# A change to a kernel

A Trainium2 kernel in raw Bass. Each change is traced through the code before it is run; then its result is given, and at the end why.

## The inputs

From the reference program:

~~~python
D_MODEL = 2048
BATCH = 1
SEQ = 512
DEPTH = 1
CHUNK = 64
D_MIX = D_MODEL
ATTN_WIDTH = D_MIX // 2
SSD_WIDTH = D_MIX - ATTN_WIDTH
ATTN_HEAD_DIM = 128
ATTN_Q_HEADS = ATTN_WIDTH // ATTN_HEAD_DIM
ATTN_KV_HEADS = 2
ROPE_THETA = 500000.0
ROPE_PARTIAL_DIV = 4
IDX_HEADS = 16
IDX_HEAD_DIM = 64
IDX_TOPK_MAX = 256
Q_BLOCK = 128
SSD_HEAD_DIM = 64
SSD_HEADS = SSD_WIDTH // SSD_HEAD_DIM
SSD_GROUPS = 4
SSD_HEADS_PER_GROUP = SSD_HEADS // SSD_GROUPS
SSD_STATE = 128
SSD_CONV = 4
SSD_CHUNK = CHUNK
SSD_XBC_WIDTH = SSD_WIDTH + 2 * SSD_GROUPS * SSD_STATE
DEEPNORM_ALPHA = (2.0 * DEPTH) ** 0.25
DEEPNORM_BETA = (8.0 * DEPTH) ** -0.25
LN_EPS = 1e-5
RMS_EPS = 1e-5
IN_WIDTHS = (
    ATTN_Q_HEADS * ATTN_HEAD_DIM,
    ATTN_KV_HEADS * ATTN_HEAD_DIM,
    ATTN_KV_HEADS * ATTN_HEAD_DIM,
    ATTN_WIDTH,
    IDX_HEADS * IDX_HEAD_DIM,
    IDX_HEAD_DIM,
    IDX_HEADS,
    SSD_WIDTH,
    SSD_XBC_WIDTH,
    SSD_HEADS,
)
IN_TOTAL = sum(IN_WIDTHS)
VALUE_COL = 2
def setup_inputs(seed=0):
    out = dict(first_inputs(seed))
    for name, value in second_inputs(seed + 1).items():
        if name != "x":
            out[name + "_2"] = value
    return out
def setup_inputs(seed=0):
    import zlib
    import numpy as np
    out = dict(_drawn_inputs(seed))
    spreads = {}
    factors = {'conv_b': 7.585,
     'ln_b': 3.834,
     'norm1_g_2': 5.291,
     'gm_norm_g_2': 8.0,
     'gm_bs_2': 4.269,
     'q_norm_g_2': 8.0,
     'k_norm_g_2': 8.0,
     'out_norm_g_2': 6.091,
     'norm2_g_2': 4.954,
     'b_group_2': 8.0,
     'b_route_2': 8.0}
    for name, (base, spread) in spreads.items():
        noise = np.random.default_rng([zlib.crc32(name.encode()), seed]).standard_normal(out[name].shape)
        drawn = base * np.exp(spread * noise) if base else spread * noise
        out[name] = __import__('jax').numpy.asarray(drawn.astype(out[name].dtype))
    for name, factor in factors.items():
        out[name] = (out[name] * factor).astype(out[name].dtype)
    return out
~~~

## The kernel

This version passes the check below. Parts that the changes do not touch are left out, as marked.

~~~python
import concourse.bass as bass
from concourse import mybir
from contextlib import ExitStack
import numpy as np
F32 = mybir.dt.float32
I32 = mybir.dt.int32
ALU = mybir.AluOpType
ACT = mybir.ActivationFunctionType
AX = mybir.AxisListType
P = 128
S = 512
D = 2048
TT = S // P
KD = D // P
# ... lines 15 to 26 left out
ALPHA = 2.0 ** 0.25
# ... lines 28 to 30 left out
C_Q, C_K, C_ZA, C_QI, C_KI, C_Z, C_XBC, C_DT = 0, 1024, 1536, 2560, 3584, 3664, 4688, 6736
def host_constants():
# ... lines 33 to 64 left out
    at, cols, out = 0, {}, []
# ... lines 66 to 74 left out
        self.eng, self.own, self.n, self.last, self.counts = eng, own, 0, None, {}
    def do(self, ins, sem=None, value=None):
        if sem is None:
            self.n += 1
            ins.then_inc(self.own, 1)
            self.last = (self.own, self.n)
        else:
            if value is None:
                value = self.counts[sem.name] = self.counts.get(sem.name, 0) + 1
            ins.then_inc(sem, 1)
            self.last = (sem, value)
    def settle(self):
        self.eng.wait_ge(*self.last)
def program(nc, a, out):
    ctx = ExitStack()
    with ctx:
# ... lines 91 to 93 left out
        def sem(name):
            if name not in sems:
                sems[name] = ctx.enter_context(nc.semaphore(name))
            return sems[name]
        RX = sb("RX", [P, 8192])
        RH = sb("RH", [P, 8192])
        RM = sb("RM", [P, 8192])
        RW = sb("RW", [P, 8192])
        RA = sb("RA", [P, 10240])
# ... lines 103 to 107 left out
        X = RX[:, :].rearrange("p (k t) -> p k t", k=KD)
        H = RH[:, :].rearrange("p (t d) -> p t d", t=TT)
        Hx = RH[:, :].rearrange("p (t q k) -> p t k q", t=TT, k=KD)
        M = RM[:, :].rearrange("p (k t) -> p k t", k=KD)
# ... lines 112 to 116 left out
        bfm = RH[:, 4096:6144].rearrange("p (g t) -> p g t", g=SG)
        cfm = RH[:, 6144:8192].rearrange("p (g t) -> p g t", g=SG)
# ... lines 119 to 125 stand in the diff
        Dm = RA[:, 7168:8192].rearrange("p (s r l) -> p s r l", s=2, r=SR)
        Mt = [RA[:, b:b + 512].rearrange("p (r l) -> p r l", r=SR) for b in (8192, 8704, 9344)]
        sqj = RA[:, 9984:10240]
        Z = RM[:, 0:4096].rearrange("p (t e) -> p t e", t=TT)
# ... lines 130 to 140 left out
        RT = RA[:, 6656:7680].rearrange("p (s n) -> p s n", s=2)
# ... lines 142 to 187 left out
        SM = sb("SM", [P, TT, 96])
# ... lines 189 to 214 left out
        ccol = sb("ccol", [P, KD])
        csil = ccol
# ... lines 217 to 223 left out
        bst = SM[:, 0, :].rearrange("p (t c s) -> p t c s", t=TT, c=4)
# ... lines 225 to 231 left out
        L = RA[:, 6144:6288].rearrange("p (t e) -> p t e", t=TT)
        L2 = RA[:, 7200:7344].rearrange("p (t e) -> p t e", t=TT)
        r4 = RA[:, 7168:7184].rearrange("p (t g) -> p t g", g=4)
        oh = RA[:, 7184:7200].rearrange("p (t g) -> p t g", g=4)
        gm1 = sb("gm1", [P, TT])
# ... lines 237 to 242 left out
        e1v = sb("e1v", [P, TT])
        e2v = sb("e2v", [P, TT])
# ... lines 245 to 283 left out
        chunks = [("xbc", w_in, C_XBC + 512 * i, 512, 16, False) for i in range(4)]
# ... lines 285 to 289 left out
        chunks += [("za", w_in, C_ZA + 512 * i, 512, 16, False) for i in range(2)]
        chunks += [("out", w_out, 512 * i, 512, 16, True) for i in range(4)]
        chunks += [(k, w_in2, c, 512, 16, True) for k, c in (("q2", 1024), ("k2", 1536), ("v2", 2048), ("va", 512), ("ua", 0))]
        chunks += [("out2", w_out2, 512 * i, 512, 8, True) for i in range(4)]
# ... lines 294 to 300 stand in the diff
            return [(h, n) for h in range(kk // 8) for n in range(1 if kind == "small" else 2)]
        def releases(c):
            return [(1, 1), (0, 1), (0, 0), (1, 0)] if c in FAST else quarters(c)
        loads, load_of, release_of = [], {}, {}
        landed = [0, 0, 0, 0]
        slots_in_turn = [0, 1, 2, 3]
        for c, ch in enumerate(chunks):
            for q in quarters(c):
                s = slots_in_turn[len(loads)]
                landed[s] += 32 if ch[0] in ("small", "out2") else 16
                load_of[c, q] = (s, landed[s])
                loads.append((c, q))
            for q in releases(c):
# ... lines 314 to 319 stand in the diff
        def plan(key, b):
            use[key] = (b, times[b])
            times[b] += 1
# ... lines 323 to 326 left out
        def posts(c):
            kind = chunks[c][0]
            i = c - first[kind]
            if kind == "xbc":
                return [("T", c, j) for j in range(4)] if i < 3 else []
# ... lines 332 to 340 stand in the diff
        def at_step(t):
            return Z_AT + t // KD, t % KD
# ... lines 343 to 372 left out
        for kt in range(KD):
            plan_aux(("xT", kt))
        plan_aux("pack")
        def plan_inside(c):
            for kt in range(KD):
# ... lines 378 to 429 left out
                if t in TURN_AT:
                    plan(("PT", *TURN_AT[t]), 6)
                if t in LOGITS_AT:
                    for r in range(2):
# ... lines 434 to 441 stand in the diff
                if c > stage[0] and c != IX_AT and c - 1 not in POST_AT.values():
# ... lines 443 to 451 left out
            if n == 1:
                plan("LT", 7)
                for tt in range(TT):
                    for q in range(2):
                        plan(("hS", tt, q), 4 + (2 * tt + q) % 3)
                for x in range(2):
                    plan(("LTT", x), 4 + x)
# ... lines 459 to 464 stand in the diff
            b, n = use[key]
            eng.wait_ge(bank_full[b], n + 1)
            return ps[b]
        def freed(key):
            b, n = use[key]
            return bank_free[b], n + 1
        small_landed = sem("small_landed")
        x_landed = sem("x_landed")
        slot_free = sem("slot_free")
        w_landed = [sem(f"w_landed{i}") for i in range(4)]
# ... lines 475 to 481 stand in the diff
        STREAM = [e for e in range(NE) if not KEPT <= e < KEPT + TWINS]
# ... lines 483 to 492 left out
        OVER_PIECES = ((12, 13, 14, 15, 16, 17), (0, 1, 2, 3, 4, 5), (6, 7, 8, 9, 10, 11), (12, 13, 14, 15, 16, 17))
        OVER_FREED = (0, -1, 0, 1)
        OVER_READ = 20
        piece_landed = [sem(f"piece{s}") for s in range(14)] + w_landed
# ... lines 497 to 502 left out
        def _(sp):
# ... lines 504 to 540 left out
            for c, q in loads:
                kind, w, col, width, kk, _ = chunks[c]
                h, half = q
                s, _ = load_of[c, q]
# ... lines 545 to 553 left out
                elif kind == "out2":
                    for part in range(2):
                        at = 4 * (1 - part)
                        sp.dma_start(W[:, s, 4 * part:4 * part + 4, :], rows[:, at:at + 4, col + 256 * half:col + 256 * half + 256]).then_inc(w_landed[s], 16)
                else:
                    at = 8 * (1 - h) if kind == "out" else 8 * h
# ... lines 560 to 610 left out
            with sp.Fori(0, NOVER // 4) as i:
                with sp.If(i * 4 < over):
                    for w in range(4):
                        u = w % 2
                        e = sp.value_load(blki[0:1, bass.ds(i * 4 + w, 1)], min_val=0, max_val=NE - 1)
                        at = OVER_PIECES[w]
                        sp.wait_ge(sem("half_up"), i * 4 + (NST + OVER_FREED[w]))
                        sp.dma_start(pieces[at[GATE0]], wgv[0][e]).then_inc(piece_landed[at[GATE0]], 16)
                        sp.dma_start(pieces[at[UP0]], wuv[0][e]).then_inc(piece_landed[at[UP0]], 16)
                        sp.wait_ge(sem("up_done"), i * 4 + (NST + OVER_FREED[w]))
                        sp.dma_start(pieces[at[GATE1]], wgv[1][e]).then_inc(piece_landed[at[GATE1]], 16)
                        sp.dma_start(pieces[at[UP1]], wuv[1][e]).then_inc(piece_landed[at[UP1]], 16)
                        sp.wait_ge(sem("down_done"), i * 4 + (NST + OVER_FREED[w]))
                        sp.dma_start(pieces[at[DOWN0]], wdv[0][e]).then_inc(piece_landed[at[DOWN0]], 16)
                        sp.dma_start(pieces[at[DOWN1]], wdv[1][e]).then_inc(piece_landed[at[DOWN1]], 16)
        @block.gpsimd
        def _(pool):
            st = Steps(pool, sem("pool_done"))
            wm = a["w_mod_2"].rearrange("(p k) n -> p k n", k=KD)
            def heads(x):
# ... lines 631 to 640 stand in the diff
                if s in GROUP_AT:
                    for c in GROUP_AT[s]:
# ... lines 643 to 659 left out
            for h in range(2):
                part = slice(1024 * h, 1024 * h + 1024)
                pool.dma_start(WR[:, 8 * h:8 * h + 8, 0:4], a["w_group_2"][0, part].rearrange("(q j) n -> q j n", j=8)).then_inc(sem("router_landed"), 16)
                pool.dma_start(WR[:, 8 * h:8 * h + 8, 4:36], a["w_route_2"][0, part].rearrange("(q j) n -> q j n", j=8)).then_inc(sem("router_landed"), 16)
            xn2_rows = xn2_d.rearrange("t (h d) -> (t h) d", h=2)
            out_rows = out[0].rearrange("t (h d) -> (t h) d", h=2)
            def gather(w, index):
                pool.indirect_dma_start(out=xg[w], out_offset=None, in_=xn2_rows, in_offset=bass.IndirectOffsetOnAxis(ap=index, axis=0),
                                        bounds_check=2 * S - 1, oob_is_err=False).then_inc(sem(f"xg_landed{w}"), 16)
# ... lines 669 to 710 left out
        def _(pe):
            def claim(key):
                b, n = use[key]
                if n:
                    pe.wait_ge(bank_free[b], n)
                return ps[b]
            def full(ins, key):
                ins.then_inc(bank_full[use[key][0]], 1)
                last[0] = (bank_full[use[key][0]], use[key][1] + 1)
            last = [None]
# ... lines 721 to 805 left out
            def beside(c, kt):
# ... lines 807 to 865 left out
            def project(c):
                kind, w, col, width, kk, token_major = chunks[c]
                act = {"out": M, "out2": yT}.get(kind, X)
                banks = []
                for kt in range(kk):
# ... lines 871 to 873 left out
                        pe.wait_ge(sem("attended"), 8)
                    if c == first["out2"]:
                        pe.wait_ge(*freed(("yT", kt)))
                    if k == 0:
                        for q in quarters(c):
                            if q[0] == h:
                                s, count = load_of[c, q]
                                pe.wait_ge(w_landed[s], count)
                    if c == 0:
                        pe.wait_ge(*freed(("xT", kt)))
                    for j in range(4):
# ... lines 885 to 887 left out
                        if kind == "small":
                            ins = nc.tensor.matmul(banks[j][:, 0:width], act[:, ka, j * P:(j + 1) * P], quarter(c, (h, 0))[:, k, 0:width],
                                                   start=kt == 0, stop=kt == kk - 1)
                            if k == 7 and j == 3 and kt < kk - 1:
                                ins.then_inc(slot_free, 1)
                        elif token_major:
                            for n in range(2):
                                ins = nc.tensor.matmul(banks[j][:, 256 * n:256 * n + 256], act[:, ka, j * P:(j + 1) * P], quarter(c, (h, n))[:, k, :],
                                                       start=kt == 0 and n == 0, stop=kt == kk - 1, skip_group_check=True)
                                if k == 7 and j == 3 and (n == 0 or kt < kk - 1):
                                    ins.then_inc(slot_free, 1)
                        else:
                            ins = nc.tensor.matmul(banks[j][:, :], quarter(c, (h, j // 2))[:, k, (j % 2) * P:(j % 2 + 1) * P], act[:, kt, :],
                                                   start=kt == 0, stop=kt == kk - 1)
                            if k == 7 and j % 2 and kt < kk - 1:
                                ins.then_inc(slot_free, 1)
                        if kt == kk - 1:
                            full(ins, key)
                            if j == 3:
                                pe.wait_ge(*last[0])
                                pe.sem_inc(slot_free, 1 if token_major else 2)
# ... lines 909 to 914 stand in the diff
                for j in range(4):
                    bk = claim(("P", c, j))
# ... lines 917 to 919 left out
                    for kt in range(kk):
                        ka = (kt + 8) % KD if c == LAST_OUT else kt
                        h, k = divmod(kt, 8)
                        for n in range(2):
                            if j == 0 and k == 0:
                                s, count = load_of[c, (h, n)]
                                pe.wait_ge(w_landed[s], count)
                            ins = nc.tensor.matmul(bk[:, 256 * n:256 * n + 256], act[:, ka, j * P:(j + 1) * P], quarter(c, (h, n))[:, k, :],
                                                   start=kt == 0 and n == 0, stop=kt == kk - 1, skip_group_check=True)
                            if j == 3 and k == 7 and (n == 0 or kt < kk - 1):
                                ins.then_inc(slot_free, 1)
                    full(ins, ("P", c, j))
                    if j == 3:
                        pe.wait_ge(*last[0])
                        pe.sem_inc(slot_free, 1)
# ... lines 935 to 954 left out
            def route_rows(tt):
# ... lines 956 to 958 left out
                for j in range(8):
                    lo = 64 * (j % 2)
                    ins = nc.tensor.matmul(bk[lo:lo + 36, tt * P:(tt + 1) * P], WR[:, 8 + j, :], XS[tt % 2][:, j, :], start=False, stop=tt == 3 and j >= 6,
                                           skip_group_check=True)
# ... lines 963 to 977 left out
            def post(c):
                kind = chunks[c][0]
                i = c - first[kind]
                for key in posts(c):
# ... lines 982 to 989 left out
                    else:
                        pe.wait_ge(sem("rope_ready"), c - first["qi"] + 1)
# ... lines 992 to 1006 left out
            def stage(n):
                for c in STAGES[n]:
                    if c == LAST_OUT:
                        project_tiles(c, {2: (0,), 3: (1, 2)})
                    elif c == LAST2:
                        project_tiles(c, {})
                    elif c == FIRST_IN:
# ... lines 1014 to 1019 stand in the diff
                        pe.wait_ge(small_landed, 16 * N_SMALL)
# ... lines 1021 to 1047 left out
            nc.tensor.matmul(bk[:, 0:P], C["before"], EM.rearrange("p t e -> p (t e)"), start=True, stop=False, skip_group_check=True)
# ... lines 1049 to 1116 left out
            with pe.Fori(0, NOVER // 4) as i:
                with pe.If(i * 4 < over):
                    for w in range(4):
                        u = w % 2
                        at = OVER_PIECES[w]
# ... lines 1122 to 1138 left out
        def _(act):
            st = Steps(act, sem("act_done"))
            def fn(dst, src, func, s=None, v=None, **kw):
                st.do(nc.scalar.activation(dst, src, func, **kw), s, v)
            for tt in range(TT):
                act.dma_start(H[:, tt, :], a["x"][0, tt * P:(tt + 1) * P, :]).then_inc(x_landed, 16)
# ... lines 1145 to 1152 stand in the diff
                for key in posts(c):
                    j = key[2]
                    bk = filled(act, key)
                    if kind == "xbc":
                        src = bk[:, :].rearrange("p (t e) -> p t e", t=TT)
                        dst = xs[:, :, (4 * i + j) * P:(4 * i + j + 1) * P] if i < 2 else btm[:, :, j * P:(j + 1) * P]
# ... lines 1159 to 1167 left out
            def work(c):
                kind = chunks[c][0]
                i = c - first[kind]
                for j in range(4):
                    key = ("P", c, j)
                    if kind == "xbc":
                        if j == 0 and c > 0:
                            take_post(c - 1)
# ... lines 1176 to 1181 stand in the diff
                        fn(SM[:, j, :], filled(act, key)[:, 0:96], ACT.Copy, *freed(key))
                    elif kind in ("q", "kv", "qi"):
                        bk = filled(act, key)
                        if kind == "kv":
                            fn(V[:, j, :], bk[:, 256:512], ACT.Copy)
                        fn(T[:, j, :], bk[:, :], ACT.Copy, *freed(key))
                    elif kind == "za":
                        if i:
                            act.wait_ge(sem("attended"), j + 1)
                        fn(ZA[j], filled(act, key)[:, :], ACT.Silu, *freed(key))
                    elif kind in ("va", "ua"):
                        fn((VA if kind == "va" else UA)[:, j, :], filled(act, key)[:, :], ACT.Gelu, *freed(key))
                    elif kind in ("q2", "k2"):
                        fn(T2[:, j, :], filled(act, key)[:, :], ACT.Copy, *freed(key))
                        if j == 3:
                            for tt in range(TT):
                                act.wait_ge(*freed(("P", c, tt)))
                                fn(SQ[:, tt, :], T2[:, tt, :], ACT.Square)
                    elif kind == "out2":
                        if i == 2 and j == 0:
                            for k in range(1, 8, 2):
                                fn(XP[:, k, :], filled(act, ("hR", k))[:, :], ACT.Copy, *freed(("hR", k)))
                        square_part(i, j)
                    elif kind == "v2":
                        fn(V2[:, j, :], filled(act, key)[:, :], ACT.Copy, *freed(key))
                if kind in ("small", "q", "kv", "qi", "va", "q2", "k2", "ua"):
                    st.settle()
                    act.sem_inc(sem("copied"), 1)
                if kind in ("q2", "k2"):
                    act.wait_ge(sem("mean_ready"), ("q2", "k2").index(kind) + 1)
                    fn(rs[:, 0:16], rs[:, 0:16], ACT.Sqrt, sem("root_ready"))
# ... lines 1213 to 1364 left out
            def stage(n):
                for c in STAGES[n]:
# ... lines 1367 to 1384 left out
                    if c == SB_AT + 1:
# ... lines 1386 to 1392 left out
                        take_head(3)
# ... lines 1394 to 1403 stand in the diff
                        if (c, kt) in FRONT_AT:
# ... lines 1405 to 1428 left out
                    if c == IX_AT:
                        st.settle()
                        act.sem_inc(sem("index_turned"), 1)
# ... lines 1432 to 1441 left out
            act.wait_ge(sem("attended"), 8)
# ... lines 1443 to 1449 left out
            def square_row(tt):
# ... lines 1451 to 1454 left out
                fn(XR[tt], H[:, tt, :], ACT.Square, sem("squares_done"), accum_out=ss[:, tt:tt + 1])
            def normal_row(tt):
# ... lines 1457 to 1459 left out
                fn(XR[tt], H[:, tt, :], ACT.Copy, sem("xn_tile"), scale=ss[:, 8 + tt:9 + tt])
# ... lines 1461 to 1476 left out
            take_hidden(2)
# ... lines 1478 to 1487 stand in the diff
                nc.scalar.activation(SGt[u], ps[3][:, 0:256].rearrange("p (m x s) -> p m x s", m=2, x=2)[:, :, 0, :], ACT.Silu).then_inc(sem("silu_gate"), 1)
# ... lines 1489 to 1508 left out
            act.sem_inc(sem("scattered"), 1)
            act.wait_ge(sem("out_stored"), 16 * TT)
        @block.vector
        def _(dve):
            v = nc.vector
            st = Steps(dve, sem("dve_done"))
            def tt_(dst, x, y, op, s=None, n=None):
                st.do(v.tensor_tensor(dst, x, y, op), s, n)
# ... lines 1517 to 1521 left out
            def stt(dst, x, sc, y, op0, op1, s=None, n=None):
                st.do(v.scalar_tensor_tensor(out=dst, in0=x, scalar=sc, in1=y, op0=op0, op1=op1), s, n)
            def per(x, shape):
                return x.unsqueeze(len(x.shape)).to_broadcast(shape)
            mod_step = [0]
            def mod_steps(n):
                for _ in range(n):
                    s = mod_step[0]
                    vec, kt = divmod(s, KD)
                    dve.wait_ge(mod_landed[s % 2], 16 * (s // 2 + 1))
                    if kt == 0:
                        if s:
                            filled(dve, ("mod", vec - 1))
                        ts(macc, mring[:, s % 2, :], csil[:, kt:kt + 1], None, ALU.mult, s=mod_used)
                    else:
                        st.settle()
                        stt(macc, mring[:, s % 2, :], csil[:, kt:kt + 1], macc, ALU.mult, ALU.add, s=mod_used)
                    mod_step[0] += 1
                    if kt == KD - 1:
                        st.settle()
                        dve.sem_inc(mod_ready, 1)
# ... lines 1543 to 1610 left out
            def shift_row(tt):
# ... lines 1612 to 1617 left out
                stt(mv[:, tt, 0:1], mv[:, tt, 0:1], -1.0, rs[:, tt:tt + 1], ALU.mult, ALU.mult, s=sem("shift_ready"))
# ... lines 1619 to 1627 left out
            def take_hidden(tt):
                for q in (0, 1):
                    key = ("hT", tt, q)
                    bk = filled(dve, key)
                    for k in range(4):
# ... lines 1633 to 1638 stand in the diff
                    part = H[:, tt, 1536:2048]
                    stt(part, part, ALPHA, filled(dve, key)[:, :], ALU.mult, ALU.add, *freed(key))
                    dve.wait_ge(*st.last)
                    st.do(v.bn_stats(bst[:, tt, 3, :], part))
# ... lines 1643 to 1657 left out
                take_hidden(3)
                bk = filled(dve, "wsT")
# ... lines 1660 to 1671 stand in the diff
                    n = heads * 2 * half
                    A = RT[:, 0, 0:n].rearrange("p (h d) -> p h d", h=heads)
# ... lines 1674 to 1682 left out
            def inv_mean(dst, src, n, eps, s):
                ts(dst, src, 1.0 / n, eps, ALU.mult, ALU.add)
                st.settle()
                st.do(v.reciprocal(dst, dst), s)
            def work(c):
                kind = chunks[c][0]
# ... lines 1689 to 1697 stand in the diff
                        y = CV[:, j % 2, :]
                        ts(y, bk[:, :], pack[:, 48 + e:49 + e], pack[:, 64 + e:65 + e], ALU.mult, ALU.add)
# ... lines 1700 to 1703 left out
                        dve.sem_inc(sem("conv_done"), 1)
                elif kind == "small":
# ... lines 1706 to 1712 left out
                    dve.sem_inc(sem("ki_ready"), 1)
                elif kind in ("q", "kv", "qi"):
                    dve.wait_ge(sem("copied"), c - first["qi"] + 2)
# ... lines 1716 to 1721 left out
                    dve.sem_inc(sem("rope_ready"), 1)
                elif kind == "out":
                    if i == 0:
                        dve.wait_ge(x_landed, 32 * TT)
                    for tt in range(TT):
                        key = ("P", c, tt)
                        part = H[:, tt, i * 512:(i + 1) * 512]
# ... lines 1729 to 1751 left out
            def add_part(c, tt):
# ... lines 1753 to 1756 left out
                part = H[:, tt, cols]
# ... lines 1758 to 1878 left out
                    tt_(M[:, 4 * g + j, :], M[:, 4 * g + j, :], ZA[j], ALU.mult, sem("attended"))
# ... lines 1880 to 1903 left out
            def softplus(h):
# ... lines 1905 to 1907 left out
                for j in range(4):
                    part = tri(SPall, j)[:, 0:P]
# ... lines 1910 to 1940 left out
            def gate_spatial():
# ... lines 1942 to 1962 left out
                dve.sem_inc(sem("spatial_ready"), 1)
            def stage(n):
                for c in STAGES[n]:
# ... lines 1966 to 1978 left out
                    if c == SB_AT + 1:
# ... lines 1980 to 1984 left out
                        take_values(3)
# ... lines 1986 to 1991 stand in the diff
                        if 0 <= c - ZA_AT < 2:
# ... lines 1993 to 1999 stand in the diff
                    for kt in range(KD):
                        if (c, kt) in FRONT_AT:
# ... lines 2002 to 2009 left out
                            if i < SSD_MODSTEPS:
                                mod_steps(1)
# ... lines 2012 to 2017 stand in the diff
                        index_sums()
                    if c == LAST_OUT:
                        out_last(c)
                    elif c == LAST2:
# ... lines 2022 to 2037 left out
            st.settle()
            gl = L[:, :, 0:4]
# ... lines 2040 to 2046 stand in the diff
                tt_(onehot, onehot, rank, ALU.mult)
                st.settle()
                st.do(v.tensor_reduce(scratch_max, onehot, AX.X, ALU.max))
                st.settle()
# ... lines 2051 to 2057 stand in the diff
            for g in range(NG):
                tt_(el3[:, :, g, :], L[:, :, 4 + 8 * g:12 + 8 * g], oh[:, :, g:g + 1].to_broadcast([P, TT, 8]), ALU.mult)
# ... lines 2060 to 2066 left out
            stt(el[:, :, :], o1[:, :, :], OUT_OF_REACH, el[:, :, :], ALU.mult, ALU.add)
            st.settle()
            st.do(v.tensor_reduce(e2v[:, :], el[:, :, :], AX.X, ALU.max))
# ... lines 2070 to 2076 stand in the diff
            st.settle()
            tt_(EM[:, :, :], E1[:, :, :], E2[:, :, :], ALU.add, sem("choice_ready"))
# ... lines 2079 to 2090 left out
            tt_(spots, rank_[:, :].unsqueeze(2).unsqueeze(2).to_broadcast([P, 8, 2, BLK]), spot_no, ALU.is_equal, sem("first_onehots"))
# ... lines 2092 to 2148 left out
            def take_turned(w, taken):
                for n in range(2):
                    part = slice(4 * n, 4 * n + 4)
                    ins = v.tensor_tensor(xmul[:, part], ps[n][:, :].rearrange("p (j h s) -> p j h s", j=4, h=2),
# ... lines 2153 to 2155 left out
                v.tensor_tensor(xgT[w], xmul, per(by_chunk(MV[:, 3, :]), [P, 8, 2, BLK]), ALU.add).then_inc(sem("xt_ready"), 1)
# ... lines 2157 to 2159 left out
            def take_y(u, weight):
                for n in range(2):
                    part = slice(n * 512, (n + 1) * 512)
                    ins = v.scalar_tensor_tensor(out=yb[u][:, part], in0=ps[4 + n][:, :], scalar=weight, in1=gate2[:, part], op0=ALU.mult, op1=ALU.mult)
# ... lines 2164 to 2171 left out
            stt(blk[:, :], full64[:, :], 1.0, blk[:, :], ALU.min, ALU.mult)
            st.settle()
            tt_(blk[:, :], blk[:, :], dot[:, 0], ALU.add)
# ... lines 2175 to 2181 stand in the diff
            st.do(v.reciprocal(wa, wa))
# ... lines 2183 to 2191 left out
            dve.sem_inc(sem("onehots_ready"), 1)
# ... lines 2193 to 2198 left out
            dve.sem_inc(sem("order_known"), 1)
# ... lines 2200 to 2266 left out
~~~

## The check

Each version is built for the chip and then run in the instruction-level simulator with its race detector on. The run must end, and the outputs must be finite and agree with the reference within bounds. A version can fail by a data race, a semaphore race, a deadlock, NaN or inf, wrong values, a read of memory that it has not written, or a refusal by the build. The simulator fills memory that was never written with NaN and refuses most reads of bytes that still belong to an earlier tile.

## Change 1, to the kernel above

~~~diff
--- before.py
+++ after.py
@@ -119,7 +119,10 @@
         btm = RA[:, 0:2048].rearrange("p (t e) -> p t e", t=TT)
         SL = RA[:, 2048:4096].rearrange("p (s t) -> p s t", s=4)
         CV = RA[:, 4096:5120].rearrange("p (s t) -> p s t", s=2)
-        RAW = RA[:, 5120:7168].rearrange("p (s t) -> p s t", s=4)
+        RAWS = [RA[:, b:b + 2048].rearrange("p (s t) -> p s t", s=4) for b in (5120, 7168)]
+        sums_x = [RM[:, 2048 * n:2048 * n + 2048].rearrange("p (k t) -> p k t", k=8) for n in range(4)]
+        sums_out = [RX[:, 2048 * n:2048 * n + 2048].rearrange("p (k t) -> p k t", k=8) for n in range(4)]
+        out_parts = [RA[:, 4096 + 512 * n:4608 + 512 * n].rearrange("p (t e) -> p t e", t=2) for n in range(3)]
         xdt = RA[:, 2048:4096].rearrange("p (s e) -> p s e", s=2)
         xdd = RA[:, 4096:6144].rearrange("p (s e) -> p s e", s=2)
         Hst = RA[:, 6144:7168]
@@ -294,7 +297,7 @@
         first = {}
         for n, ch in enumerate(chunks):
             first.setdefault(ch[0], n)
-        FAST_X, FAST_OUT = [], []
+        FAST_X, FAST_OUT = [1, 2, 3], [first["out"] + 1, first["out"] + 2]
         FAST = FAST_X + FAST_OUT
         def quarters(c):
             kind, kk = chunks[c][0], chunks[c][4]
@@ -314,6 +317,15 @@
                 release_of[c, q] = len(slots_in_turn) - 3
                 slots_in_turn.append(load_of[c, q][0])
         last_release = [max(release_of[x] for x in loads if load_of[x][0] == s) for s in range(4)]
+        SEVEN = (("M1", "A11", (0, 0), 0), ("M5", "S1", (0, 1), 1), ("M2", "A12", (1, 0), 0), ("M3", "S4", (1, 1), 1),
+                 ("M6", "S2", (0, 1), 2), ("M7", "S3", (0, 0), 3), ("M4", "A22", (1, 0), 0))
+        def left(c, name):
+            act, sums = (M, sums_out) if c in FAST_OUT else (X, sums_x)
+            if name[0] == "S":
+                return sums[int(name[1]) - 1]
+            tokens, h = int(name[1]) - 1, int(name[2]) - 1
+            at = 8 * (1 - h) if c in FAST_OUT else 8 * h
+            return act[:, at:at + 8, 256 * tokens:256 * tokens + 256]
         def quarter(c, q):
             return W[:, load_of[c, q][0], :, :]
         use, times = {}, [0] * 8
@@ -332,9 +344,10 @@
             if kind in ("q", "qi", "q2", "k2"):
                 return [("T", c, j) for j in range(4)]
             return []
-        MODSUM_AT = {(2, 10): 0, (5, 2): 1, (9, 4): 2, (13, 4): 3, (15, 4): 4}
+        MODSUM_AT = {(3, 6): 0, (8, 4): 1, (10, 4): 2, (13, 4): 3, (15, 4): 4}
         MODSUM = {18: 5}
-        MODSTEPS = {0: 8, 1: 8, 2: 8, 3: 8, 8: 8, 11: 8, 14: 10, 15: 8, 16: 8}
+        MODSTEPS = {1: 4, 2: 6, 3: 4, 8: 4, 9: 12, 11: 8, 14: 10}
+        EARLY_MODSTEPS, GATED_MODSTEPS = 6, 4
         SSD_MODSTEPS = 8
         Z_AT = first["z"]
         SSD_FIRST = 8
@@ -434,8 +447,12 @@
                         plan(("S", LOGITS_AT[t], r), 4 + r)
         for n, stage in enumerate(STAGES):
             for c in stage:
-                for j in range(4):
-                    plan(("P", c, j), j)
+                if c in FAST:
+                    for name, _, _, b in SEVEN:
+                        plan(("P", c, name), (b + 2 * (FAST.index(c) % 2)) % 4)
+                else:
+                    for j in range(4):
+                        plan(("P", c, j), j)
                 plan_inside(c)
                 if c in MODSUM:
                     plan_aux(("mod", MODSUM[c]))
@@ -459,6 +476,9 @@
                 plan("rank", 6)
                 plan("slots0", 5)
                 plan("slots", 6)
+        LEFT_ORDER = ("S1", "S2", "S4", "S3")
+        def left_sums(c, name):
+            return 4 * (c in FAST_OUT) + LEFT_ORDER.index(name) + 1
         bank_full = [sem(f"bank_full{i}") for i in range(8)]
         bank_free = [sem(f"bank_free{i}") for i in range(8)]
         def filled(eng, key):
@@ -475,7 +495,6 @@
         mod_landed = [sem("mod_landed0"), sem("mod_landed1")]
         mod_used = sem("mod_used")
         mod_ready = sem("mod_ready")
-        xT_dve, xT_act = sem("xT_dve"), sem("xT_act")
         SMALL = []
         N_SMALL = 23
         LAST_OUT, FIRST_IN = first["out"] + 3, first["q2"]
@@ -631,10 +650,11 @@
                 return x.rearrange("p (h e) -> p h e", e=64)
             def per_head(x):
                 return x.unsqueeze(2).to_broadcast([P, 16, 64])
-            GROUP_AT = {34: (0, 1), 37: (2,), 41: (3,)}
+            before_z = EARLY_MODSTEPS + sum(MODSTEPS.get(c, 0) for c in range(Z_AT))
+            GROUP_AT = {before_z + 2: (0, 1), before_z + 5: (2,), before_z + 9: (3,)}
             for s in range(6 * KD):
                 v, kt = divmod(s, KD)
-                if s == 34:
+                if s == before_z + 2:
                     pool.wait_ge(small_landed, 16 * N_SMALL)
                     pool.wait_ge(sem("dtA_ready"), 1)
                     pool.wait_ge(sem("cum_exp"), 1)
@@ -909,6 +929,35 @@
                     if c == 0 and kt + 4 < kk:
                         turn_x(kt + 4)
                     beside(c, kt)
+            def project_seven(c):
+                token_major = chunks[c][5]
+                kt = 0
+                for n, (name, factor, q, _) in enumerate(SEVEN):
+                    a = left(c, factor)
+                    b = quarter(c, q)
+                    bk = claim(("P", c, name))
+                    if factor[0] == "S":
+                        pe.wait_ge(sem("left_sums"), left_sums(c, factor))
+                    if name in ("M1", "M2", "M3"):
+                        s, count = load_of[c, q]
+                        pe.wait_ge(w_landed[s], count)
+                    elif name in ("M5", "M6", "M7"):
+                        pe.wait_ge(sem("right_sums"), 3 * FAST.index(c) + ("M5", "M6", "M7").index(name) + 1)
+                    for k in range(8):
+                        for j in range(2):
+                            part, tile = slice(256 * j, 256 * j + 256), slice(j * P, j * P + P)
+                            x, y = (a[:, k, tile], b[:, k, :]) if token_major else (b[:, k, tile], a[:, k, :])
+                            ins = nc.tensor.matmul(bk[:, part], x, y, start=name not in ("M2", "M3") and k + j == 0, stop=k == 7, skip_group_check=True)
+                            if k + j == 0 and name in ("M6", "M7", "M4"):
+                                ins.then_inc(slot_free, 1)
+                            if k == 7 and j == 1:
+                                full(ins, ("P", c, name))
+                                if name == "M4":
+                                    pe.wait_ge(*last[0])
+                                    pe.sem_inc(slot_free, 1)
+                            if (16 * n + 2 * k + j + 1) % 7 == 0:
+                                beside(c, kt)
+                                kt += 1
             def project_tiles(c, between):
                 act = {"out": M, "out2": yT}.get(chunks[c][0], X)
                 kk = chunks[c][4]
@@ -1014,6 +1063,8 @@
                         project_tiles(c, {0: (3,)})
                         pe.wait_ge(sem("late_landed"), 32)
                         transposes("wsT", [WS[:, g, :] for g in range(4)])
+                    elif c in FAST:
+                        project_seven(c)
                     else:
                         project(c)
                     if c == 0:
@@ -1145,8 +1196,16 @@
             for kt in range(1, KD, 2):
                 bk = filled(act, ("xT", kt))
                 fn(X[:, kt, :], bk[:, :], ACT.Copy, *freed(("xT", kt)))
-            act.wait_ge(small_landed, 16 * N_SMALL)
-            fn(csil[:, :], ccol[:, :], ACT.Silu, sem("csil_ready"))
+                if kt == 7:
+                    act.wait_ge(small_landed, 16 * N_SMALL)
+                    fn(csil[:, :], ccol[:, :], ACT.Silu, sem("csil_ready"))
+            def pair(bk):
+                return bk[:, :].rearrange("p (t n) -> p t n", t=2)
+            def copy_product(c, name, dst):
+                key = ("P", c, name)
+                fn(dst, pair(filled(act, key)), ACT.Copy, *freed(key))
+            def raw(c, tokens, columns):
+                return RAWS[c % 2][:, 2 * columns:2 * columns + 2, 256 * tokens:256 * tokens + 256]
             def take_post(c):
                 kind = chunks[c][0]
                 i = c - first[kind]
@@ -1176,6 +1235,10 @@
                         act.wait_ge(sem("conv_done"), 4 * i + j + 1)
                         dst = SL[:, j, :] if i < 2 else (bfm if i == 2 else cfm)[:, j, :]
                         fn(dst, CV[:, j % 2, :], ACT.Silu, sem("silu_done"))
+                        if c + 1 in FAST and j == 1:
+                            copy_product(c + 1, "M1", raw(c + 1, 0, 1))
+                        if c + 1 in FAST and j == 3:
+                            copy_product(c + 1, "M5", raw(c + 1, 1, 1))
                     elif kind == "z":
                         fn(Z[:, j, i * 512:(i + 1) * 512], filled(act, key)[:, :], ACT.Silu, *freed(key))
                     elif kind == "small":
@@ -1394,10 +1457,17 @@
                         work(c)
                         gated2()
                         continue
-                    if chunks[c][0] == "xbc":
+                    if chunks[c][0] == "xbc" and c in FAST:
+                        copy_product(c, "M2", raw(c, 0, 0))
+                    elif chunks[c][0] == "xbc":
                         for j in range(4):
                             key = ("P", c, j)
-                            fn(RAW[:, j, :], filled(act, key)[:, :], ACT.Copy, *freed(key))
+                            fn(RAWS[c % 2][:, j, :], filled(act, key)[:, :], ACT.Copy, *freed(key))
+                    if c in FAST_OUT:
+                        if FAST_OUT.index(c):
+                            act.wait_ge(*freed(("P", c - 1, "M4")))
+                        copy_product(c, "M1", out_parts[0])
+                        copy_product(c, "M5", out_parts[1])
                     if c == Z_AT:
                         ssd_first()
                     for kt in range(KD):
@@ -1478,10 +1548,10 @@
             normal_row(3)
             take_hidden(3)
             stage(1)
-            act.wait_ge(sem("group_in"), 1)
-            fn(r4[:, :, :], r4[:, :, :], ACT.Exp, sem("group_exp"))
-            act.wait_ge(sem("pair_in"), 1)
-            fn(e2v[:, :], e2v[:, :], ACT.Exp, sem("pair_exp"))
+            act.wait_ge(sem("gates_in"), 1)
+            fn(r4[:, :, :], r4[:, :, :], ACT.Exp, sem("gates_exp"))
+            act.wait_ge(sem("gates_in"), 2)
+            fn(e2v[:, :], e2v[:, :], ACT.Exp, sem("gates_exp"))
             def copy_gu(u):
                 nc.scalar.activation(GUs[u], ps[2][:, 0:256], ACT.Copy).then_inc(sem("gu_copied"), 1)
             def silu_gate(u):
@@ -1633,6 +1703,77 @@
                         kt = 4 * q + k
                         ts(X[:, kt, tt * P:(tt + 1) * P], bk[:, k * P:(k + 1) * P], G1[:, kt:kt + 1], MV[:, 0, kt:kt + 1], ALU.mult, ALU.add,
                            *(freed(key) if k == 3 else (None, None)))
+            def pair(bk):
+                return bk[:, :].rearrange("p (t n) -> p t n", t=2)
+            def product(c, name):
+                return pair(filled(dve, ("P", c, name)))
+            def sum_left(c):
+                A = {x: left(c, x) for x in ("A11", "A12", "A21", "A22", "S1", "S2", "S3", "S4")}
+                tt_(A["S1"], A["A21"], A["A22"], ALU.add, sem("left_sums"))
+                dve.wait_ge(*st.last)
+                tt_(A["S2"], A["S1"], A["A11"], ALU.subtract, sem("left_sums"))
+                dve.wait_ge(*st.last)
+                tt_(A["S4"], A["A12"], A["S2"], ALU.subtract, sem("left_sums"))
+                tt_(A["S3"], A["A11"], A["A21"], ALU.subtract, sem("left_sums"))
+            def first_sum(c):
+                for q in ((0, 0), (0, 1)):
+                    s, count = load_of[c, q]
+                    dve.wait_ge(w_landed[s], count)
+                tt_(quarter(c, (0, 1)), quarter(c, (0, 1)), quarter(c, (0, 0)), ALU.subtract, sem("right_sums"))
+            def other_sums(c):
+                s, count = load_of[c, (1, 1)]
+                dve.wait_ge(w_landed[s], count)
+                filled(dve, ("P", c, "M5"))
+                dve.wait_ge(sem("right_sums"), 3 * FAST.index(c) + 1)
+                b11, b12, b21, b22 = (quarter(c, q) for q in ((0, 0), (0, 1), (1, 0), (1, 1)))
+                tt_(b12, b22, b12, ALU.subtract, sem("right_sums"))
+                dve.wait_ge(sem("right_sums"), 3 * FAST.index(c) + 2)
+                tt_(b11, b12, b11, ALU.subtract)
+                filled(dve, ("P", c, "M2"))
+                tt_(b21, b21, b12, ALU.subtract)
+                st.settle()
+                dve.sem_inc(sem("right_sums"), 1)
+            def combine_first(c, d12):
+                dve.wait_ge(*freed(("P", c, "M1")))
+                tt_(d12, d12, product(c, "M6"), ALU.add, *freed(("P", c, "M6")))
+            def combine_raw(c):
+                d12, d21, d22 = (RAWS[c % 2][:, 2 * n:2 * n + 2, 256 * t:256 * t + 256] for t, n in ((0, 1), (1, 0), (1, 1)))
+                combine_first(c, d12)
+                mod_steps(1)
+                dve.wait_ge(*freed(("P", c, "M6")))
+                tt_(d21, d12, product(c, "M7"), ALU.add, *freed(("P", c, "M7")))
+                tt_(d12, d12, product(c, "M3"), ALU.add, *freed(("P", c, "M3")))
+                dve.wait_ge(*freed(("P", c, "M7")))
+                dve.wait_ge(*freed(("P", c, "M5")))
+                tt_(d22, d22, d21, ALU.add)
+                tt_(d21, d21, product(c, "M4"), ALU.add, *freed(("P", c, "M4")))
+            def combine_out(c):
+                i = c - first["out"]
+                def h(tokens, columns):
+                    at = 512 * i + 256 * columns
+                    return H[:, 2 * tokens:2 * tokens + 2, at:at + 256]
+                d12, d22, d21 = out_parts
+                stt(h(0, 0), h(0, 0), ALPHA, product(c, "M2"), ALU.mult, ALU.add, *freed(("P", c, "M2")))
+                combine_first(c, d12)
+                mod_steps(2)
+                dve.wait_ge(*freed(("P", c, "M6")))
+                stt(h(0, 1), h(0, 1), ALPHA, d12, ALU.mult, ALU.add)
+                tt_(d21, d12, product(c, "M7"), ALU.add, *freed(("P", c, "M7")))
+                st.settle()
+                tt_(h(0, 1), h(0, 1), product(c, "M3"), ALU.add, *freed(("P", c, "M3")))
+                dve.wait_ge(*freed(("P", c, "M7")))
+                dve.wait_ge(*freed(("P", c, "M5")))
+                tt_(d22, d22, d21, ALU.add)
+                stt(h(1, 0), h(1, 0), ALPHA, d21, ALU.mult, ALU.add)
+                st.settle()
+                stt(h(1, 1), h(1, 1), ALPHA, d22, ALU.mult, ALU.add)
+                tt_(h(1, 0), h(1, 0), product(c, "M4"), ALU.add, *freed(("P", c, "M4")))
+                dve.wait_ge(*freed(("P", c, "M2")))
+                dve.wait_ge(*freed(("P", c, "M3")))
+                dve.wait_ge(*freed(("P", c, "M4")))
+                st.settle()
+                for tt in range(TT):
+                    st.do(v.bn_stats(bst[:, tt, i, :], H[:, tt, i * 512:(i + 1) * 512]))
             def out_last(c):
                 def residual(tt):
                     key = ("P", c, tt)
@@ -1660,12 +1801,19 @@
                 tt_(WS[:, :, :], bk[:, :].rearrange("p (g t) -> p g t", g=4), C["upto"].unsqueeze(1).to_broadcast([P, 4, P]), ALU.mult, *freed("wsT"))
             for kt in range(0, KD, 2):
                 st.do(v.tensor_copy(X[:, kt, :], filled(dve, ("xT", kt))[:, :]), *freed(("xT", kt)))
+                if kt in (8, 10, 12):
+                    if kt == 8:
+                        dve.wait_ge(sem("csil_ready"), 1)
+                    mod_steps(1)
+            dve.wait_ge(*freed(("xT", KD - 2)))
+            dve.wait_ge(*freed(("xT", KD - 1)))
+            sum_left(1)
+            mod_steps(EARLY_MODSTEPS - 3)
             dve.wait_ge(sem("const_landed"), 16)
             dve.wait_ge(small_landed, 16 * N_SMALL)
             st.do(v.tensor_copy(pack[:, 0:102], filled(dve, "pack")[:, 0:102]), *freed("pack"))
             st.settle()
             ts(pack[:, 102:103], pack[:, 96:97], float(DH) ** -0.5, None, ALU.mult)
-            dve.wait_ge(sem("csil_ready"), 1)
             def rotate(view, cos, sin, heads, half):
                 for tt in range(TT):
                     x = view[:, tt]
@@ -1689,9 +1837,13 @@
                 i = c - first[kind]
                 if kind == "xbc":
                     for j in range(4):
-                        key = ("P", c, j)
-                        dve.wait_ge(*freed(key))
-                        bk = RAW[:, j, :]
+                        if c in FAST:
+                            for name in ("M2", "M3", "M4"):
+                                dve.wait_ge(*freed(("P", c, name)))
+                            st.settle()
+                        else:
+                            dve.wait_ge(*freed(("P", c, j)))
+                        bk = RAWS[c % 2][:, j, :]
                         e = 4 * i + j
                         if e >= 2:
                             dve.wait_ge(sem("silu_done"), e - 1)
@@ -1986,6 +2138,8 @@
                         scale_head(3)
                         gate_spatial()
                         continue
+                    if c in FAST_OUT:
+                        first_sum(c)
                     for kt in range(KD):
                         if (c, kt) in MODSUM_AT:
                             mod_take(MODSUM_AT[c, kt])
@@ -1993,7 +2147,25 @@
                             attend(KD * (c - ZA_AT) + kt)
                     if c == ZA_AT + 1:
                         gate_heads(1)
+                    if chunks[c][0] == "xbc":
+                        if c in FAST:
+                            other_sums(c)
+                            mod_steps(MODSTEPS[c] - 1)
+                            combine_raw(c)
+                        if c + 1 in FAST:
+                            first_sum(c + 1)
+                        work(c)
+                        continue
+                    if c in FAST_OUT:
+                        other_sums(c)
+                        mod_steps(6)
+                        combine_out(c)
+                        continue
                     mod_steps(MODSTEPS.get(c, 0))
+                    if c == first["out"]:
+                        filled(dve, ("P", c - 1, 3))
+                        dve.wait_ge(sem("attended"), 8)
+                        sum_left(c + 1)
                     if c == Z_AT:
                         take_sums()
                         dve.wait_ge(sem("cum_exp"), 1)
@@ -2012,6 +2184,7 @@
                     if c == Z_AT + 2:
                         back(15)
                         gate_rows()
+                        mod_steps(GATED_MODSTEPS)
                     if c in MODSUM:
                         mod_take(MODSUM[c])
                     if c == IX_AT:
@@ -2040,7 +2213,7 @@
             st.do(v.tensor_reduce(gm1[:, :], gl, AX.X, ALU.max))
             st.settle()
             tt_(r4[:, :, :], gl, per(gm1[:, :], [P, TT, 4]), ALU.subtract)
-            tt_(oh[:, :, :], gl, per(gm1[:, :], [P, TT, 4]), ALU.is_equal, sem("group_in"))
+            tt_(oh[:, :, :], gl, per(gm1[:, :], [P, TT, 4]), ALU.is_equal, sem("gates_in"))
             def first_of(onehot, scratch_max, width):
                 rank = C["rank4" if width == 4 else "rank8"].unsqueeze(1).to_broadcast([P, TT, width])
                 st.settle()
@@ -2051,7 +2224,7 @@
                 tt_(onehot, onehot, per(scratch_max, [P, TT, width]), ALU.is_equal)
                 st.settle()
             first_of(oh[:, :, :], tmx[:, :], 4)
-            dve.wait_ge(sem("group_exp"), 1)
+            dve.wait_ge(sem("gates_exp"), 1)
             st.do(v.tensor_reduce(pg[:, :], r4[:, :, :], AX.X, ALU.add))
             st.settle()
             st.do(v.reciprocal(pg[:, :], pg[:, :]))
@@ -2070,7 +2243,7 @@
             st.settle()
             tt_(o2[:, :, :], el[:, :, :], per(e2v[:, :], [P, TT, 8]), ALU.is_equal)
             first_of(o2[:, :, :], tmx[:, :], 8)
-            tt_(e2v[:, :], e2v[:, :], e1v[:, :], ALU.subtract, sem("pair_in"))
+            tt_(e2v[:, :], e2v[:, :], e1v[:, :], ALU.subtract, sem("gates_in"))
             for E, o in ((E1, o1), (E2, o2)):
                 for g in range(NG):
                     tt_(E[:, :, 8 * g:8 * g + 8], o[:, :, :], oh[:, :, g:g + 1].to_broadcast([P, TT, 8]), ALU.mult)
@@ -2175,7 +2348,7 @@
             st.settle()
             eq, dest = BVW[:, :, 1], BVW[:, :, 0]
             tt_(eq, per(blk[:, :], [P, 8, NCOL]), C["block_no"][:, 0:NCOL].unsqueeze(1).to_broadcast([P, 8, NCOL]), ALU.is_equal)
-            dve.wait_ge(sem("pair_exp"), 1)
+            dve.wait_ge(sem("gates_exp"), 2)
             wa, wb = wab[:, 0:TT], wab[:, TT:2 * TT]
             ts(wa, e2v[:, :], 1.0, None, ALU.add)
             st.settle()
~~~

### Trace

**Step 1. Hunks.**
- `RAW` becomes `RAWS[0]` (RA 5120:7168) and `RAWS[1]` (RA 7168:9216). New views: `sums_x` (RM), `sums_out` (RX), `out_parts` (RA 4096:5632).
- `FAST` = chunks 1, 2, 3, out+1, out+2, so `releases` returns its FAST order.
- `SEVEN`, `left`: seven products, left operands of shape [P, 8, 256].
- `MODSUM_AT`, `MODSTEPS`, early and gated mod steps are re-timed.
- `plan`: bank `(b + 2*(index % 2)) % 4` per product; `left_sums` counts.
- `xT_dve`, `xT_act` removed; semaphores `left_sums`, `right_sums` added; four gate semaphores merged into `gates_in`, `gates_exp`.
- Pool: `GROUP_AT` keyed on `before_z`.
- PE: `project_seven`.
- ACT: `csil` Silu moved to kt 7; copies of M1, M5, M2.
- DVE: left sums, right sums in place in W, `combine_raw`, `combine_out`, stage wiring.

**Step 2. Algebra.** S1=A21+A22, S2=S1−A11, S4=A12−S2, S3=A11−A21. M1=A11·B11. `first_sum` makes b12=T1=B12−B11, so M5=S1·T1. M2=A12·B21 accumulates on M1 (bank b=0), giving C11. M3=S4·B22 accumulates on M5 (b=1). `other_sums`: b12=B22−T1=T2; b11=T2−B11=B22−B12=T3; b21=B21−T2. M6=S2·T2, M7=S3·T3, M4=A22·(B21−T2). Then d12=M1+M6, d21=d12+M7, C12=d12+(M5+M3), C22=M5+d21, C21=d21+M4. Expanded, C21 = A21·B11+A22·B21, the required block. `raw(c,0,1)` holds M1 and ends as tokens 0, columns 1, which is C12. For out chunks, `at = 8*(1-h)` matches the weight load's `at`.

**Step 3. PSUM flags and banks.** M1 has `start` only at `k + j == 0`. The Trainium skill, "PSUM — Partial Sum Buffer", states that this clears the bits over the whole bank, so the j=1 half overwrites at k=0. It also states that engine reads leave the bits set, so M2 with no `start` adds to M1's data. For c=1 (index 0): M1, M2, M4 on bank 0; M5, M3 on bank 1; M6 on 2; M7 on 3. `claim` of M2 waits for `bank_free` from ACT's copy of M1; M4 waits for the copy of M2; M3 for the copy of M5. For c=2 the banks shift by 2: M1 takes bank 2 after DVE frees M6 of c=1. Each use has exactly one freer, so every read is fenced from the next write.

**Step 4. In-place W writes against PE reads.** b12 is rewritten after `filled(M5)`. PE issues M1 before M5, and the Trainium skill, "TensorE: Matmul & The Clock Gate", states that matmuls complete in program order, so b11 is also free. b21 waits `filled(M2)`. `right_sums` for index n: `first_sum` gives 3n+1 (M5), T2 gives 3n+2 (M6), the settled `sem_inc` gives 3n+3 (M7). M4 has no wait of its own but follows M7's. `st.settle()` waits on the b21 write, which is the last DVE op. The b11 write is the op before it on a strict FIFO queue, with its own increment counted below that value.

**Step 5. Slots.** Four `slot_free` increments per FAST chunk: the first matmul of M6 (M3 done, releases (1,1)), of M7 (M6 done, (0,1)), of M4 (M7 done, (0,0)), and the `sem_inc` after M4 ((1,0)). This is the order in `releases`. Does DVE still read a released slot? T2 reads b22 before `right_sums` 3n+2, which M6 waits on. The b21 write reads b12 before 3n+3, which M7 waits on. `first_sum(c+1)` needs loads (0,0) and (0,1) of c+1, released at M6 and M7 of c, both before `combine_raw(c)` ends. No cycle arises.

**Step 6. Loop counts.** `beside` fires when `(16n+2k+j+1) % 7 == 0` over 1..112: 16 calls, kt 0..15. Mod steps made on printed lines: 3+3 early; chunks 1, 2, 3 give 3+1, 5+1, 3+1 = 14, running total 20; SSD 8 gives 28; gated 4 gives 32; then 4+12+8+10 = 34 gives 66; out+1 and out+2 give 6+2 each, 82. Before the change the printed total was 74+8 = 82, so the counts agree. Step 16 waits `filled(("mod",0))`. It is the first step of c=3, and PE's sum sits at (3,6), position 49, the first matmul of M3. M3 needs only ACT's M5 copy and `left_sums` 3, neither behind DVE's step 16. `before_z` = 20, the old 32 re-based, and `+2` matches the old 34. `beside` and `mod_take` are left out.

**Step 7. RAWS reuse.** ACT writes `raw(2,0,1)` in `RAWS[0]` at `work(1)` j=1, after `conv_done` 6, so the conv reads of chunk 0 are done. `raw(1,·)` in `RAWS[1]` is a first write. `raw(3,0,1)` follows `conv_done` 10, past chunk 1. `copy_product(c,"M2")` follows `work(c-1)`. DVE's conv waits on freed M2, M3, M4 and `st.settle()`. d22's write `tt_(d22, d22, d21)` precedes the M4 op that is waited on. It also reads d21 just before the next op rewrites d21, a same-engine write-after-read in FIFO order. `Dm` and `Mt` share RA 7168+, but their writers in the SSD phase are left out.

**Step 8. Left sums.** `sum_left(1)` waits on freed xT 14 (DVE's last copy) and xT 15 (ACT's last), covering X. S2 and S4 each follow `dve.wait_ge(*st.last)`. The order S1, S2, S4, S3 gives 1..4, matching `LEFT_ORDER`; the out set gives 5..8. `sums_x` in RM[0:4096] overlaps `Z`. ACT writes Z only after `filled` of a z bank, later than PE's last chunk-3 read. `sums_out` overwrites X after `filled(("P", c-1, 3))`, the last za matmul, which is X's last printed reader. M is read after `attended` 8.

**Step 9. `combine_out`.** d12 is read after freed M6; `st.settle()` precedes the M3 add and the h(1,1) step. ACT rewrites `out_parts[0..1]` for out+2 after freed M4 of out+1, a DVE op later than the last d22 read. For out+1, RA 4096:5120 is written after `filled(M1)`; some of its earlier users are left out. `x_landed` is waited at out i=0. Each op has at most one PSUM input.

**Step 10. Gates and csil.** `gates_in` reaches 1 at `oh`, 2 at `e2v`, both on DVE in order. `gates_exp` reaches 1, then 2, from ACT. The second increment of `gates_in` follows DVE's wait on `gates_exp` 1, which follows ACT's wait on `gates_in` 1. `gates_exp` 2 follows `gates_in` 2, so each wait has one meaning. `csil_ready` is waited at kt 8 before the first mod step. No printed line uses `xT_dve` or `xT_act`.

**Step 11. Weighing.** No printed line shows a fault; the algebra, banks, slots and counts close. The riskiest new access is the in-place rewrite of W quarters, closed by `filled(dve, ("P", c, "M5"))`, `filled(M2)` and the `right_sums` waits. Residual risk lies in unprinted RA users and same-engine write-after-read pairs. The version is expected to pass.

Verdict before the run: it passes the check (chance of passing: 66 in 100).

### Result

The version passed the check. It also gave the right result on a Trainium2 chip.

## Why change 1 passed

A near version failed with a data race:

~~~text
RaceCondition: Single-core race (core 0)
READ(RW) without proper synchronization with prior op WRITE(RW) which is DVE instruction #67, but this READ is only synchronized with DVE instructions through #66.
Prior Instruction I-10651 : DVE TensorTensor wait:S[right_sums]>=4 out=[dt.float32@RW_set+2048:[[8192, 128], [1, 2048]]] in=[dt.float32@RW_set+4096:[[8192, 128], [1, 2048]], dt.float32@RW_set+2048:[[8192, 128], [1, 2048]]] op=AluOpType.subtract  update:S[right_sums]++1
[cut]
~~~

From that version to this one:

~~~diff
--- before.py
+++ after.py
@@ -1728,5 +1728,5 @@
                 b11, b12, b21, b22 = (quarter(c, q) for q in ((0, 0), (0, 1), (1, 0), (1, 1)))
                 tt_(b12, b22, b12, ALU.subtract, sem("right_sums"))
-                dve.wait_ge(*st.last)
+                dve.wait_ge(sem("right_sums"), 3 * FAST.index(c) + 2)
                 tt_(b11, b12, b11, ALU.subtract)
                 filled(dve, ("P", c, "M2"))
@@ -2139,4 +2139,6 @@
                         gate_spatial()
                         continue
+                    if c in FAST_OUT:
+                        first_sum(c)
                     for kt in range(KD):
                         if (c, kt) in MODSUM_AT:
@@ -2156,5 +2158,4 @@
                         continue
                     if c in FAST_OUT:
-                        first_sum(c)
                         other_sums(c)
                         mod_steps(6)
~~~

The change rewrites weight quarters in place on VectorE, so each rewrite needs a wait before its next reader. The tightest place is in `other_sums`: `tt_(b12, b22, b12, ALU.subtract, sem("right_sums"))` writes T2 into b12, and the next op, `tt_(b11, b12, b11, ALU.subtract)`, reads it. The Trainium skill, "VectorE: DVE Perf Modes", states that the pipeline drain does not make a same-engine read-after-write safe, so queue order does not close this pair. The line `dve.wait_ge(sem("right_sums"), 3 * FAST.index(c) + 2)` does: T2's own increment brings the count to 2, 5, 8, 11, 14 for the five chunks.

The near version had `dve.wait_ge(*st.last)` there. By the code, `Steps.do` counts only increments made through `do`, while the third increment per chunk is `dve.sem_inc(sem("right_sums"), 1)`, which it misses. Chunk 1 is unaffected, with value 2. For chunk 2, `first_sum` is recorded as 3 (real 4) and T2 as 4 (real 5), so the wait was already met by `first_sum`. The message fits: the prior write waits on `right_sums` >= 4, which is 3·1+1, updates RW_set+2048 in place and increments `right_sums`. That is T2 of chunk 2. The reader is cut off in the message, which shows it synchronized through #66 only. By the code, the first reader of b12 after T2 is the b11 op, directly behind the changed wait, while M6 waits on `right_sums` 5. The other difference moves `first_sum` of the out chunks and does not touch chunk 2.

The trace in hindsight. One claim is false: step 6 says that M3 needs only ACT's M5 copy and `left_sums` 3, but `project_seven` also makes M3 wait on `w_landed` for quarter (1, 1). That load is not behind DVE's step 16 either, so the step's conclusion stands. Steps 2 to 5 decided the pass; step 4 gave the `right_sums` values 3n+1, 3n+2, 3n+3 correctly. It applied them only to PE's waits and never examined the DVE pair T2 then b11, the place where the near version raced, nor that `Steps.counts` misses the `sem_inc`. Step 6 rested on the left-out `beside` and `mod_take`, step 7 on the left-out writers of `Dm` and `Mt`, step 9 on left-out users of RA 4096:5120. The check's pass settles those doubts and the same-engine write-after-read pairs for the race detector.

To carry over. Where a helper tracks a semaphore's value by counting its own increments, check every raw `sem_inc` on that semaphore and recompute each derived wait for the second trip, not only the first. An in-place VectorE write read by the next VectorE op needs, between them, a wait that covers that write or an explicit drain; a wait on the write's own semaphore must take its true count.
